# A change to a kernel

A Trainium2 kernel in Tile. Each change is traced through the code before it is run; then its result is given, and at the end why.

## The inputs

From the reference program:

~~~python
D_MODEL = 1024
BATCH = 1
SEQ = 512
DEPTH = 1
MEM_LEN = 256
CONV_CH = 512
CONV_GROUPS = 8
CONV_WIDTH = 3
MOBA_HEADS = 8
MOBA_HEAD_DIM = 64
MOBA_WIDTH = MOBA_HEADS * MOBA_HEAD_DIM
MOBA_BLOCK = 256
MOBA_TOPK = 3
MOBA_QCHUNK = 16
MEM_HEADS = 4
MEM_HEAD_DIM = 128
MEM_WIDTH = MEM_HEADS * MEM_HEAD_DIM
N_BRANCH = 3
IN_SPLITS = [CONV_CH, CONV_CH, CONV_CH, MOBA_WIDTH, MOBA_WIDTH, MOBA_WIDTH, MEM_WIDTH,
             D_MODEL, D_MODEL, D_MODEL]
IN_COLS = sum(IN_SPLITS)
D_FF = 2816
FFN_CONV_WIDTH = 3
EPS = 1e-6
kernel_name = "hybrid_gated_conv_moba_memxattn_block"
_drawn_inputs = setup_inputs
def setup_inputs(seed: int = 0) -> dict:
    key = jax.random.key(seed)
    ks = jax.random.split(key, 24)
    nrm = lambda k, shape, scale: jax.random.normal(k, shape, jnp.float32) * scale
    D = D_MODEL
    return {
        "x": nrm(ks[0], (BATCH, SEQ, D), 1.0),
        "mem": nrm(ks[1], (BATCH, MEM_LEN, D), 1.0),
        "g_mix": 1.0 + nrm(ks[2], (D,), 0.02),
        "w_in": nrm(ks[3], (D, IN_COLS), D ** -0.5),
        "b_gate": nrm(ks[4], (N_BRANCH * D,), 0.02),
        "conv_w": nrm(ks[5], (CONV_WIDTH, CONV_CH), CONV_WIDTH ** -0.5),
        "conv_b": nrm(ks[6], (CONV_CH,), 0.02),
        "moba_q_gain": 1.0 + nrm(ks[7], (MOBA_HEAD_DIM,), 0.02),
        "moba_k_gain": 1.0 + nrm(ks[8], (MOBA_HEAD_DIM,), 0.02),
        "g_mem": 1.0 + nrm(ks[9], (D,), 0.02),
        "w_mem_kv": nrm(ks[10], (D, 2 * MEM_WIDTH), D ** -0.5),
        "memq_gain": 1.0 + nrm(ks[11], (MEM_HEAD_DIM,), 0.02),
        "memk_gain": 1.0 + nrm(ks[12], (MEM_HEAD_DIM,), 0.02),
        "w_br_conv": nrm(ks[13], (CONV_CH, D), CONV_CH ** -0.5),
        "w_br_moba": nrm(ks[14], (MOBA_WIDTH, D), MOBA_WIDTH ** -0.5),
        "w_br_mem": nrm(ks[15], (MEM_WIDTH, D), MEM_WIDTH ** -0.5),
        "w_o": nrm(ks[16], (D, D), D ** -0.5),
        "g_ffn": 1.0 + nrm(ks[17], (D,), 0.02),
        "w_up": nrm(ks[18], (D, 2 * D_FF), D ** -0.5),
        "ffn_conv_w": nrm(ks[19], (FFN_CONV_WIDTH, D_FF), FFN_CONV_WIDTH ** -0.5),
        "ffn_conv_b": nrm(ks[20], (D_FF,), 0.02),
        "w_down": nrm(ks[21], (D_FF, D), D_FF ** -0.5),
    }
def setup_inputs(seed=0):
    import zlib
    import numpy as np
    out = dict(_drawn_inputs(seed))
    spreads = {}
    factors = {'g_mix': 2.931,
     'b_gate': 8.0,
     'conv_b': 21.052,
     'moba_q_gain': 25.127,
     'moba_k_gain': 30.624,
     'g_mem': 8.0,
     'memq_gain': 8.0,
     'memk_gain': 8.0,
     'g_ffn': 14.063,
     'ffn_conv_b': 19.57}
    for name, (base, spread) in spreads.items():
        noise = np.random.default_rng([zlib.crc32(name.encode()), seed]).standard_normal(out[name].shape)
        drawn = base * np.exp(spread * noise) if base else spread * noise
        out[name] = __import__('jax').numpy.asarray(drawn.astype(out[name].dtype))
    for name, factor in factors.items():
        out[name] = (out[name] * factor).astype(out[name].dtype)
    return out
~~~

## The kernel

This version passes the check below.

~~~python
from contextlib import ExitStack
import concourse.bass as bass
import concourse.bass_isa as bass_isa
import concourse.tile as tile
from concourse import mybir
from concourse._compat import with_exitstack
F32 = mybir.dt.float32
FR = mybir.dt.float32r
AF = mybir.ActivationFunctionType
ALU = mybir.AluOpType
RED = bass_isa.ReduceOp
AX = mybir.AxisListType
P = 128
S = 512
D = 1024
KD = D // P
ML = 256
NF = 22
EPS = 1e-6
NEG = -3.0e38
LOOK = 2
AHEAD = 5
NWARM = 16
FAST = frozenset(range(6, 21))
LEAD = 7
SPILL = (14, 15, 16, 17)
PLAN = """
x0 c0 c1 x1 c2 x2 q0 q1 x0 c0 c1 Q0 x1 c2 Q1 c3 x3 x4 q2 c4 x2 q1 c3 Q2 q3 x5 x6 c5 q4 x7 x3 Q3
x4 q2 c4 Q4 q3 x5 Q5 q5 q6 q7 x6 c5 Q6 q4 x7 q5 q6 q7 m0 m1 m2 m3 c6 m4 m5 m6 m7 R0 R0 m0 R0 R0
m1 R0 c7 m2 m3 c6 R0 R0 R0 R0 R0 m4 m5 m6 m7 c7 n0 n1 n2 n3 Q7 Q7 c8 c8 n4 n5 n6 n7 s0 s1 K0 K1
c9 c9 s2 s3 N0 c10 h0 N0 c10 N0 h0 N0 h0 N0 K2 c11 h1 c11 N0 h1 h1 K3 c12 h2 c12 N0 h2 N0 h2 N0
K0 K1 V0 V1 c13 h3 c13 h3 h3 V2 V3 K2 K3 c14 h4 c14 h4 h4 V4 V5 c15 h5 c15 h5 h5 V6 V7 N0 c16 h6
c16 h6 h6 C0 h7 h7 h7
"""
VEC = {}
_c = 0
for _n, _w in (
    ("g_mix", 8), ("g_mem", 8), ("g_ffn", 8), ("b_gate", 24),
    ("conv_w", 12), ("conv_b", 4),
    ("q_gain", 1), ("k_gain", 1), ("mq_gain", 1), ("mk_gain", 1),
    ("f_w", 66), ("f_b", 22),
):
    VEC[_n] = (_c, _w)
    _c += _w
NVEC = _c
T_B, T_C, T_X, T_Q, T_K, T_V, T_QM, T_G = 0, 4, 8, 12, 16, 20, 24, 28
def weight_units():
    u = []
    def inner(m, c, nk):
        u.extend((m, k, c) for k in range(nk))
    def outer(m, cs, nk):
        u.extend((m, k, c) for k in range(nk) for c in cs)
    outer("w_in", range(T_QM, T_QM + 4), KD)
    for c in range(4):
        inner("w_mem_kv", c, KD)
    outer("w_mem_kv", range(4, 8), KD)
    for c in range(4):
        for t in (T_C, T_X, T_B):
            inner("w_in", t + c, KD)
    for p in range(4):
        if p == 3:
            outer("w_in", range(T_V, T_V + 4), KD)
        inner("w_in", T_Q + p, KD)
        inner("w_in", T_K + p, KD)
    for g, m, ahead in ((0, "w_br_conv", 0), (2, "w_br_mem", 0), (1, "w_br_moba", AHEAD)):
        n = max(ahead, 1)
        for j in range(n):
            inner("w_in", T_G + 8 * g + j, KD)
        for j in range(8):
            inner(m, j, 4)
            if n + j < 8:
                inner("w_in", T_G + 8 * g + n + j, KD)
    outer("w_o", range(4), KD)
    for c in range(4, 8):
        inner("w_o", c, KD)
    outer("w_up", (0, NF, 1, NF + 1), KD)
    for f in range(2, NF):
        if f in FAST:
            for ks in (range(4), range(4, KD)):
                for c in (f, NF + f):
                    u.extend(("w_up", k, c) for k in ks)
        else:
            inner("w_up", f, KD)
            inner("w_up", NF + f, KD)
    outer("w_down", range(4), NF)
    for c in range(4, 8):
        inner("w_down", c, NF)
    return u
def piece_sizes(n):
    s = [2, 2, 4]
    while sum(s) < n:
        s.append(min(8, n - sum(s)))
    return s
@with_exitstack
def layer_kernel(ctx: ExitStack, tc: tile.TileContext, xT, memT, vecs, ws, outT):
    nc = tc.nc
    units = weight_units()
    sizes = piece_sizes(len(units))
    cp = ctx.enter_context(tc.tile_pool(name="cp", bufs=1))
    wp = ctx.enter_context(tc.tile_pool(name="wp", bufs=3))
    tp = ctx.enter_context(tc.tile_pool(name="tp", bufs=8))
    ps = ctx.enter_context(tc.tile_pool(name="ps", bufs=1, space=bass.MemoryType.PSUM))
    hp = ctx.enter_context(tc.tile_pool(name="hp", bufs=16))
    mp = ctx.enter_context(tc.tile_pool(name="mp", bufs=8))
    ctx.enter_context(tc.manual_schedule(engines={mybir.EngineType.PE}))
    mid = ctx.enter_context(ExitStack())
    cm = mid.enter_context(tc.tile_pool(name="cm", bufs=1))
    count = [0]
    def nm(s):
        count[0] += 1
        return f"{s}_{count[0]}"
    tmps = [0]
    def tmp(n=S, dt=F32):
        i = tmps[0]
        if i is not None:
            tmps[0] = (i + 1) % 10
            if i >= 8:
                return cm.tile([P, n], dt, tag="tmp", name=nm("tmp"), bufs=2)
        return tp.tile([P, n], dt, tag="tmp", name=nm("tmp"), bufs=8)
    PSB = {"acc": 4, "s": 2, "m": 2}
    def bank(tag="acc"):
        return ps.tile([P, 512], F32, tag=tag, name=nm(tag), bufs=PSB[tag])
    warm = cm.tile([P, ML], FR, name="warm")
    nc.vector.memset(warm.bitcast(F32), 0.0)
    vec = cp.tile([P, NVEC], F32, name="vec")
    nc.scalar.dma_start(vec, vecs)
    def V(name, i=0):
        c = VEC[name][0] + i
        return vec[:, c : c + 1]
    nc.scalar.preload_act_table_set("natural_log_exp_and_others")
    eps = cp.tile([P, 1], F32, name="eps")
    nc.vector.memset(eps, EPS)
    half_b = cp.tile([P, 24], F32, name="half_b")
    tasks = []
    clock = [0]
    def spawn(gen, delay=0):
        tasks.append([clock[0] + delay, gen])
    def advance():
        clock[0] += 1
        for t in list(tasks):
            if t[0] <= clock[0]:
                try:
                    t[0] = clock[0] + next(t[1])
                except StopIteration:
                    tasks.remove(t)
    st = {"u": 0, "left": 0, "off": 0, "loaded": 0, "dram": 0, "cut": 0, "use": 0, "n": 0, "look": 0}
    raws, cuts = {}, {}
    def load_piece():
        i = st["loaded"]
        if i >= len(sizes):
            return
        n = sizes[i]
        raw = wp.tile([P, 8 * P], F32, tag="raw", name=nm("raw"), bufs=3)
        d0 = st["dram"]
        nc.sync.dma_start(
            raw[:, : n * P], ws[d0 : d0 + n * P * P].rearrange("(p c) -> p c", p=P)
        )
        st["dram"] = d0 + n * P * P
        raws[i] = raw
        st["loaded"] = i + 1
    def cut_steps():
        i = st["cut"]
        if i >= len(sizes):
            return
        while st["loaded"] <= i:
            load_piece()
        m = sizes[i] * P
        raw = raws.pop(i)
        hi = wp.tile([P, 8 * P], FR, tag="hi", name=nm("hi"), bufs=3)
        lo = wp.tile([P, 8 * P], FR, tag="lo", name=nm("lo"), bufs=3)
        nc.scalar.activation(hi[:, :m], raw[:, :m], AF.Copy)
        st["cut"] = i + 1
        yield
        nc.vector.tensor_sub(lo[:, :m], raw[:, :m], hi[:, :m].bitcast(F32))
        cuts[i] = (hi, lo)
    def cut_piece():
        for _ in cut_steps():
            pass
    def take(want, n=1):
        for i in range(n):
            assert units[st["u"] + i] == want[i], (units[st["u"] + i], want[i])
        if st["left"] == 0:
            i = st["use"]
            st["use"] = i + 1
            while st["cut"] <= min(i + st["look"], len(sizes) - 1):
                cut_piece()
            while st["loaded"] < min(st["cut"] + 2, len(sizes)):
                load_piece()
            cuts.pop(i - 1, None)
            st["left"], st["off"] = sizes[i], 0
        assert st["left"] >= n
        hi, lo = cuts[st["use"] - 1]
        o = st["off"] * P
        st["off"] += n
        st["left"] -= n
        st["u"] += n
        return hi[:, o : o + n * P], lo[:, o : o + n * P]
    def passed(n):
        st["n"] += n
        while st["n"] >= 4:
            st["n"] -= 4
            advance()
    def mm3(out, l, r, start, stop):
        nc.tensor.matmul(out, l[0], r[0], start=start, stop=False)
        nc.tensor.matmul(out, l[1], r[0], start=False, stop=False)
        nc.tensor.matmul(out, l[0], r[1], start=False, stop=stop)
    def split_steps(dst, src, scale=None):
        hi, lo = dst
        if scale is None:
            nc.scalar.activation(hi, src, AF.Copy)
            yield
            nc.vector.tensor_sub(lo, src, hi.bitcast(F32))
        else:
            nc.scalar.activation(hi, src, AF.Copy, scale=scale)
            yield
            nc.vector.scalar_tensor_tensor(
                lo, src, scale, hi.bitcast(F32), op0=ALU.mult, op1=ALU.subtract
            )
    def split(dst, src, scale=None):
        for _ in split_steps(dst, src, scale):
            pass
    def proj_inner(mat, col, rhs, tag="acc"):
        out = bank(tag)
        nk = len(rhs)
        for k in range(nk):
            mm3(out, take([(mat, k, col)]), rhs[k], k == 0, k == nk - 1)
            if k < nk - 1:
                passed(1)
        return out
    def proj_outer(mat, cols, rhs, tags):
        outs = [bank(t) for t in tags]
        nk = len(rhs)
        for k in range(nk):
            for o, c in zip(outs, cols):
                mm3(o, take([(mat, k, c)]), rhs[k], k == 0, k == nk - 1)
            if k < nk - 1:
                passed(len(cols))
        return outs
    def small(n):
        return tp.tile([P, n], F32, tag=f"ty{n}", name=nm("ty"), bufs=6)
    def fold(dst, src, op):
        nc.vector.tensor_reduce(
            dst, src.rearrange("p (b i) -> p b i", i=32), axis=AX.X, op=op, apply_transpose=True
        )
    def spread(dst, src):
        n = src.shape[-1]
        nc.vector.transpose(
            dst.rearrange("p (b i) -> p b i", i=32),
            src.unsqueeze(2).to_broadcast([src.shape[0], n, 32]),
        )
    def join_steps(part, op, width=P, act=True):
        def shift(n):
            swap = small(part.shape[-1])
            for a in range(0, P, n):
                dst, src = swap[a : a + n, :], part[a ^ n : (a ^ n) + n, :]
                if act:
                    nc.scalar.activation(dst, src, AF.Copy)
                else:
                    nc.vector.tensor_copy(dst, src)
            return swap
        if width == P:
            swap = shift(64)
            yield
            nc.vector.tensor_tensor(part, part, swap, op=op)
            yield
        swap = shift(32)
        yield
        nc.vector.tensor_tensor(part, part, swap, op=op)
    def join(part, op, width=P):
        for _ in join_steps(part, op, width):
            pass
    def root_steps(w, v):
        s = small(v.shape[-1])
        nc.scalar.activation(s, v, AF.Ln, bias=eps)
        nc.scalar.activation(s, s, AF.Exp, scale=-0.5)
        yield
        nc.vector.scalar_tensor_tensor(w, v, EPS, s, op0=ALU.add, op1=ALU.mult)
        yield
        nc.vector.scalar_tensor_tensor(w, w, -0.5, s, op0=ALU.mult, op1=ALU.mult)
        yield
        nc.vector.scalar_tensor_tensor(w, w, 1.5, s, op0=ALU.add, op1=ALU.mult)
    def inv_root(v):
        w = small(v.shape[-1])
        for _ in root_steps(w, v):
            pass
        return w
    def row_steps(out, w, mean):
        part = small(mean.shape[-1] // 32)
        fold(part, mean, ALU.add)
        yield
        yield from join_steps(part, ALU.add, act=False)
        yield
        yield from root_steps(w, part)
        yield
        spread(out, w)
    def head_norm(q, gain, wait):
        n = q.shape[-1]
        sq = tmp()[:, :n]
        nc.scalar.activation(sq, q, AF.Square, scale=P ** -0.5)
        part = small(n // 32)
        fold(part, sq, ALU.add)
        join(part, ALU.add)
        r = inv_root(part)
        yield wait
        rows = tmp()[:, :n]
        spread(rows, r)
        nc.vector.scalar_tensor_tensor(q, q, gain, rows, op0=ALU.mult, op1=ALU.mult)
    yp = mid.enter_context(tc.tile_pool(name="yp", bufs=8))
    att = mid.enter_context(ExitStack())
    vp = att.enter_context(tc.tile_pool(name="vp", bufs=8))
    sp = att.enter_context(tc.tile_pool(name="sp", bufs=2))
    start = ExitStack()
    start.enter_context(
        tc.manual_schedule(
            engines={
                mybir.EngineType.DVE, mybir.EngineType.Activation, mybir.EngineType.SP
            }
        )
    )
    xr, mraw, xs = [], [], []
    def load_x(k):
        xr.append(mp.tile([P, S], F32, tag="mj", name=nm("xr")))
        nc.sync.dma_start(xr[k], xT[:, k, :])
    def load_mem(k):
        mr = vp.tile([P, 2, ML], F32, tag="v", name=nm("mr"))
        nc.sync.dma_start(mr, memT[:, k : k + 2, :])
        mraw.extend([mr[:, 0, :], mr[:, 1, :]])
    for step in "xwwxwxxwxxwxxmwmmm":
        if step == "x":
            load_x(len(xr))
        elif step == "w":
            load_piece()
        else:
            load_mem(len(mraw))
    ss_x = vp.tile([P, S], F32, tag="v", name="ss_x")
    rb = cm.tile([P, S], F32, name="rb")
    spots = [("st", 9)] * 8 + [("ph", 4)] * 3 + [("pl", 4)] * 3 + [("S", 2)] * 2
    spots = iter(spots)
    def spot():
        tag, n = next(spots)
        return sp.tile([P, 1280 if tag == "S" else S], FR, tag=tag, name=nm("xs"), bufs=n)[:, :S]
    junk = bank("s")
    for _ in range(NWARM):
        nc.tensor.matmul(junk[:, :ML], warm[:, :P], warm, start=True, stop=True)
    ss_m = sp.tile([P, ML], F32, tag="mb", name="ss_m", bufs=2)
    rmb = sp.tile([P, ML], F32, tag="mb", name="rmb", bufs=2)
    rmw = cp.tile([P, 8], F32, name="rmw")
    rmcol = cp.tile([P, 2], F32, name="rmcol")
    qacc = [bank("acc") for _ in range(4)]
    mh, hx, qm_n, kk, km, vm = ([] for _ in range(6))
    def x_split(k):
        xs.append((spot(), spot()))
        yield from split_steps(xs[k], xr[k], V("g_mix", k))
    def m_split(k):
        t = yp.tile([P, 2 * ML], FR, tag="yb", name=nm("mh"), bufs=8)
        mh.append((t[:, :ML], t[:, ML:]))
        yield from split_steps(mh[k], mraw[k], V("g_mem", k))
    def x_square(k):
        t = tmp() if k else ss_x
        nc.scalar.activation(t, xr[k], AF.Square, scale=D ** -0.5)
        yield
        if k:
            nc.vector.tensor_add(ss_x, ss_x, t)
    def m_square(k):
        t = tmp()[:, :ML] if k else ss_m
        nc.scalar.activation(t, mraw[k], AF.Square, scale=D ** -0.5)
        if k:
            nc.gpsimd.tensor_add(ss_m, ss_m, t)
        yield
    def q_scale(i):
        q = yp.tile([P, S], F32, tag="yr", name=nm("qmn"), bufs=7)
        nc.vector.tensor_mul(q, qacc[i], rb)
        qm_n.append(q)
        yield
    def h_steps(k):
        hl = tuple(hp.tile([P, S], FR, tag="h", name=nm("h")) for _ in range(2))
        nc.vector.scalar_tensor_tensor(
            xr[k], xr[k], V("g_mix", k), rb, op0=ALU.mult, op1=ALU.mult
        )
        yield
        hx.append(hl)
        yield from split_steps(hl, xr[k])
    def qm(k):
        for c in range(4):
            if k == KD - 1 and c == 2:
                yield
            mm3(qacc[c], take([("w_in", k, T_QM + c)]), xs[k], k == 0, k == KD - 1)
        yield
    def mem_k(c):
        acc = bank("s" if c < 2 else "acc")
        for k in range(KD):
            mm3(acc[:, :ML], take([("w_mem_kv", k, c)]), mh[k], k == 0, k == KD - 1)
        kk.append(tmp()[:, :ML])
        yield
        nc.scalar.activation(kk[c], acc[:, :ML], AF.Copy)
    vacc = []
    def mem_v(k):
        if k == 0:
            vacc.extend(bank("acc") for _ in range(2))
        w = take([("w_mem_kv", k, 4 + c) for c in range(4)], 4)
        for t in range(2):
            l = tuple(a[:, t * P : (t + 1) * P] for a in mh[k])
            mm3(vacc[t], l, w, k == 0, k == KD - 1)
        yield
    first = []
    def conv_c(i):
        first.append(proj_inner("w_in", T_C, xs))
        yield
    begin = {
        "x": x_split, "m": m_split, "q": x_square, "n": m_square, "h": h_steps,
        "c": lambda i: cut_steps(), "Q": qm, "K": mem_k, "V": mem_v, "C": conv_c, "s": q_scale,
        "R": lambda i: row_steps(rb, small(16), ss_x), "N": lambda i: row_steps(rmb, rmw, ss_m),
    }
    steps = {}
    for step in PLAN.split():
        if step not in steps:
            steps[step] = begin[step[0]](int(step[1:]))
        next(steps[step], None)
    st["look"] = LOOK
    start.close()
    nc.vector.tensor_scalar_mul(
        half_b, vec[:, VEC["b_gate"][0] : VEC["b_gate"][0] + 24], 0.5
    )
    def mem_values():
        for a in range(4):
            r = slice(32 * a, 32 * a + 32)
            nc.scalar.activation(rmcol[r, :], rmw[r, a:8:4], AF.Copy)
        for t in range(2):
            hl = tuple(vp.tile([P, S], FR, tag="v", name=nm("vm")) for _ in range(2))
            split(hl, vacc[t], rmcol[:, t : t + 1])
            vm.append(hl)
        yield 1
    spawn(mem_values(), 1)
    def mem_key(i):
        t = vp.tile([P, 2 * ML], FR, tag="v", name=nm("km"))
        hl = (t[:, :ML], t[:, ML : 2 * ML])
        km.append(hl)
        nc.vector.tensor_mul(kk[i], kk[i], rmb)
        yield from head_norm(kk[i], V("mk_gain"), 2)
        split(hl, kk[i])
    for i in range(4):
        spawn(mem_key(i), 2 + 4 * i)
    y_mem = []
    def mem_head(i):
        qh = (
            sp.tile([P, S], FR, tag="st", name=nm("qmh"), bufs=9),
            sp.tile([P, S], FR, tag="st", name=nm("qml"), bufs=9),
        )
        yield from head_norm(qm_n[i], V("mq_gain"), 4)
        split(qh, qm_n[i])
        yield 4
        sb = sp.tile([P, 1280], F32, tag="S", name=nm("S"), bufs=2)
        for t in range(2):
            acc = bank("s")
            l = tuple(a[:, t * P : (t + 1) * P] for a in km[i])
            mm3(acc, l, qh, True, True)
            nc.scalar.activation(sb[:, t * S : (t + 1) * S], acc, AF.Copy)
        mx = tmp()
        nc.vector.tensor_max(mx, sb[:, :S], sb[:, S : 2 * S])
        mb = sp.tile([P, S], F32, tag="mb", name=nm("mb"), bufs=2)
        nc.gpsimd.partition_all_reduce(mb, mx, P, RED.max)
        pr = []
        for t in range(2):
            a = sb[:, t * S : (t + 1) * S]
            nc.vector.tensor_sub(a, a, mb)
            nc.scalar.activation(a, a, AF.Exp, scale=128.0 ** -0.5)
            hl = tuple(
                sp.tile([P, S], FR, tag=g, name=nm(g), bufs=4) for g in ("ph", "pl")
            )
            split(hl, a)
            pr.append(hl)
        nc.vector.tensor_add(mx, sb[:, :S], sb[:, S : 2 * S])
        part = small(16)
        fold(part, mx, ALU.add)
        join(part, ALU.add)
        nc.vector.reciprocal(part, part)
        yield 6
        acc = bank("m")
        for t in range(2):
            l = tuple(a[:, i * P : (i + 1) * P] for a in vm[t])
            mm3(acc, l, pr[t], t == 0, t == 1)
        y = yp.tile([P, S], F32, tag="yr", name=nm("ymem"), bufs=7)
        s = tmp()
        spread(s, part)
        nc.vector.tensor_mul(y, acc, s)
        y_mem.append(y)
    for i in range(4):
        spawn(mem_head(i), 1 + 7 * i)
    def conv3(u, w, b):
        t = tmp()
        nc.scalar.activation(t, u[:, 0:S], AF.Identity, bias=b, scale=w[0])
        nc.vector.scalar_tensor_tensor(t, u[:, 1 : S + 1], w[1], t, op0=ALU.mult, op1=ALU.add)
        nc.vector.scalar_tensor_tensor(t, u[:, 2 : S + 2], w[2], t, op0=ALU.mult, op1=ALU.add)
        return t
    y_conv = []
    for c in range(4):
        src = xs if c == 0 else hx
        cc = tmp()
        if c == 0:
            nc.vector.tensor_mul(cc, first[0], rb)
            nc.vector.tensor_mul(cc, cc, rb)
        else:
            nc.scalar.activation(cc, proj_inner("w_in", T_C + c, src), AF.Copy)
        passed(1)
        acc = proj_inner("w_in", T_X + c, src)
        u = tp.tile([P, S + 2], F32, tag="u", name=nm("u"), bufs=2)
        nc.gpsimd.memset(u[:, 0:2], 0.0)
        nc.vector.tensor_mul(u[:, 2 : S + 2], acc, cc)
        t = conv3(u, [V("conv_w", 4 * i + c) for i in range(3)], V("conv_b", c))
        passed(1)
        acc = proj_inner("w_in", T_B + c, src)
        if c == 0:
            nc.vector.tensor_mul(t, t, rb)
        nc.vector.tensor_mul(t, acc, t)
        hl = tuple(yp.tile([P, S], FR, tag="yb", name=nm("yc"), bufs=8) for _ in range(2))
        split(hl, t)
        y_conv.append(hl)
        passed(1)
    qkn = [[None, None] for _ in range(4)]
    def halves(j):
        return slice(64 * j, 64 * j + 64), slice(64 - 64 * j, 128 - 64 * j)
    def pair(p):
        part = small(32)
        for i, first in enumerate((T_Q, T_K)):
            t = mp.tile([P, S], F32, tag="mj", name=nm("qkn"))
            qkn[p][i] = t
            acc = proj_inner("w_in", first + p, hx)
            nc.scalar.activation(t, acc, AF.Copy)
            sq = tmp()
            nc.scalar.activation(sq, acc, AF.Square, scale=64.0 ** -0.5)
            fold(part[:, 16 * i : 16 * i + 16], sq, ALU.add)
            passed(1)
        join(part, ALU.add, 64)
        r = inv_root(part)
        for i, gain in enumerate(("q_gain", "k_gain")):
            rows = tmp()
            spread(rows, r[:, 16 * i : 16 * i + 16])
            t = qkn[p][i]
            nc.vector.scalar_tensor_tensor(t, t, V(gain), rows, op0=ALU.mult, op1=ALU.mult)
    vt = []
    def values():
        accs = [bank("acc") for _ in range(4)]
        for k in range(KD):
            w = take([("w_in", k, T_V + c) for c in range(4)], 4)
            for t in range(4):
                l = tuple(a[:, t * P : (t + 1) * P] for a in hx[k])
                mm3(accs[t], l, w, k == 0, k == KD - 1)
            if k < KD - 1:
                passed(4)
        for t in range(4):
            tiles = []
            for i in range(2):
                w = vp.tile([P, S], FR, tag="v", name=nm("v"))
                vw = w.rearrange("p (q b c) -> p q b c", q=2, b=4)
                src = accs[t][:, 256 * i : 256 * i + 256]
                src = src.rearrange("p (q j c) -> p q j c", q=2, j=2)
                with tc.high_priority():
                    split((vw[:, :, 0:4:3, :], vw[:, :, 1:3, :]), src)
                tiles.append(w)
            vt.append(tiles)
        passed(4)
    OFF = (0, 512, 896, 1152)
    pairs, qs = {}, {}
    def moba_head(h):
        p, j = divmod(h, 2)
        own, oth = halves(j)
        kn = qkn[p][1][own, :]
        if j == 0:
            qs[p] = tuple(
                sp.tile([P, S], FR, tag="st", name=nm(n), bufs=9)
                for n in ("qh", "ql", "qh", "ql")
            )
            split(qs[p][:2], qkn[p][0])
            for a, b in zip(qs[p][:2], qs[p][2:]):
                for dst, src in (
                    (b[own, :], a[oth, :]), (b[oth, :], a[oth, :]), (a[oth, :], a[own, :])
                ):
                    nc.sync.dma_start(dst.bitcast(F32), src.bitcast(F32))
        q_hi, q_lo = qs[p][2 * j : 2 * j + 2]
        k2 = sp.tile([P, S], FR, tag="st", name=nm("k2"), bufs=9)
        nc.scalar.activation(k2[own, :], kn, AF.Copy)
        nc.vector.tensor_sub(k2[oth, :], kn, k2[own, :].bitcast(F32))
        yield 5
        sb = sp.tile([P, 1280], F32, tag="S", name=nm("S"), bufs=2)
        for t in range(4):
            q0 = min(P * t, 256)
            n = S - q0
            acc = bank("s")
            l = k2[:, t * P : (t + 1) * P]
            nc.tensor.matmul(acc[:, :n], l, q_hi[:, q0:], start=True, stop=False)
            nc.tensor.matmul(acc[:, :n], l, q_lo[:, q0:], start=False, stop=True)
            w = S - P * t
            nc.scalar.activation(sb[:, OFF[t] : OFF[t] + w], acc[:, n - w : n], AF.Copy)
            dg = sb[:, OFF[t] : OFF[t] + P]
            nc.gpsimd.affine_select(
                dg, dg, pattern=[[1, P]], compare_op=ALU.is_ge, fill=NEG,
                base=0, channel_multiplier=-1,
            )
            if t == 1:
                yield 1
        mx = tmp()
        nc.vector.tensor_copy(mx[:, 0:P], sb[:, 0:P])
        nc.vector.tensor_max(mx[:, P:], sb[:, P:S], sb[:, OFF[1] : OFF[1] + 384])
        for t in (2, 3):
            c = slice(P * t, S)
            nc.vector.tensor_max(mx[:, c], mx[:, c], sb[:, OFF[t] : OFF[t] + S - P * t])
        mb = sp.tile([P, S], F32, tag="mb", name=nm("mb"), bufs=2)
        nc.gpsimd.partition_all_reduce(mb, mx, P, RED.max)
        acc = None
        for t in range(4):
            w = S - P * t
            q0 = min(P * t, 256)
            n = S - q0
            a = sb[:, OFF[t] : OFF[t] + w]
            nc.vector.tensor_sub(a, a, mb[:, P * t :])
            nc.scalar.activation(a, a, AF.Exp, scale=0.125)
        for t in range(4):
            w = S - P * t
            q0 = min(P * t, 256)
            n = S - q0
            a = sb[:, OFF[t] : OFF[t] + w]
            hl = tuple(
                sp.tile([P, S], FR, tag=g, name=nm(g), bufs=4) for g in ("ph", "pl")
            )
            if w < n:
                for b in hl:
                    nc.gpsimd.memset(b[:, : n - w].bitcast(F32), 0.0)
            split(tuple(b[:, n - w : n] for b in hl), a)
            if t > 0:
                c = slice(P * t, S)
                nc.vector.tensor_add(sb[:, c], sb[:, c], a)
            if t == 3:
                part = small(16)
                fold(part, sb[:, :S], ALU.add)
                join(part, ALU.add)
                nc.vector.reciprocal(part, part)
            if t in (1, 3):
                yield 6 if t == 1 else 1
            else:
                last = hl
                continue
            if acc is None:
                acc = bank("m")
            for i, x in ((t - 1, last), (t, hl)):
                c0 = 256 * (p % 2) + P * j
                l = vt[i][p // 2][:, c0 : c0 + P]
                i0 = min(P * i, 256)
                for b in x:
                    nc.tensor.matmul(
                        acc[:, i0:], l, b[:, : S - i0],
                        start=i == 0 and b is x[0], stop=i == 3 and b is x[1],
                    )
        if j == 0:
            y = yp.tile([P, S], F32, tag="yr", name=nm("ym"), bufs=7)
            pairs[p] = (y, tmp())
        y, lt = pairs[p]
        nc.scalar.activation(y[own, :], acc[oth, :], AF.Copy)
        nc.vector.tensor_add(y[own, :], y[own, :], acc[own, :])
        spread(lt[own, :], part[own, :])
        if j == 1:
            nc.vector.tensor_mul(y, y, lt)
    for p in range(4):
        if p == 3:
            values()
        pair(p)
        if p == 0:
            for h in range(8):
                spawn(moba_head(h), 11 + 76 * h // 10)
    merged = [None] * 8
    def gate(g, j, z):
        acc = proj_inner("w_in", T_G + 8 * g + j, hx)
        i = 8 * g + j
        nc.scalar.activation(z, acc, AF.Tanh, bias=half_b[:, i : i + 1], scale=0.5)
        passed(1)
    def branch(g, mat, y, last=None, zs=()):
        zs = list(zs)
        for j in range(8):
            if len(zs) == 0:
                zs.append(tmp())
                gate(g, 0, zs[0])
            z = zs[j]
            acc = proj_inner(mat, j, y)
            if merged[j] is None:
                merged[j] = mp.tile([P, S], F32, tag="mj", name=nm("mj"))
                nc.vector.scalar_tensor_tensor(
                    merged[j], z, 1.0, acc, op0=ALU.add, op1=ALU.mult
                )
            else:
                nc.vector.scalar_tensor_tensor(z, z, 1.0, acc, op0=ALU.add, op1=ALU.mult)
                nc.vector.tensor_add(merged[j], merged[j], z)
            if last is not None:
                last(j)
            passed(1)
            if len(zs) < 8:
                zs.append(tmp())
                gate(g, len(zs) - 1, zs[-1])
    def split_y(src):
        out = []
        for a in src:
            hl = tuple(yp.tile([P, S], FR, tag="yb", name=nm("yb"), bufs=8) for _ in range(2))
            split(hl, a)
            out.append(hl)
        return out
    branch(0, "w_br_conv", y_conv)
    branch(2, "w_br_mem", split_y(y_mem))
    zs = []
    for j in range(AHEAD):
        zs.append(yp.tile([P, S], F32, tag="yr", name=nm("z"), bufs=7) if j < 3 else tmp())
        gate(1, j, zs[j])
    while tasks:
        advance()
    y_moba = split_y([pairs[p][0] for p in range(4)])
    att.close()
    op = mid.enter_context(tc.tile_pool(name="op", bufs=16))
    xres = op.tile([P, KD, S], F32, tag="xres", name="xres", bufs=1)
    nc.sync.dma_start(xres, xT)
    mg = []
    def merged_done(j):
        hl = tuple(op.tile([P, S], FR, tag="mg", name=nm("mg")) for _ in range(2))
        split(hl, merged[j], 0.5)
        mg.append(hl)
    branch(1, "w_br_moba", y_moba, merged_done, zs)
    x2, h2 = [], []
    ss_2 = yp.tile([P, S], F32, tag="yr", name="ss_2", bufs=7)
    dp = ctx.enter_context(tc.tile_pool(name="dp", bufs=1, space=bass.MemoryType.DRAM))
    x2d = dp.tile([KD, P, S], F32, name="x2d")
    md = {f: dp.tile([P, S], F32, name=f"md{f}") for f in SPILL}
    def residual(acc, k):
        x = mp.tile([P, S], F32, tag="mj", name=nm("x2"))
        nc.vector.tensor_add(x, acc, xres[:, k, :])
        hl = tuple(hp.tile([P, S], FR, tag="h", name=nm("h2")) for _ in range(2))
        split(hl, x, V("g_ffn", k))
        nc.sync.dma_start(x2d[k], x)
        x2.append(x)
        h2.append(hl)
        if k == 0:
            nc.scalar.activation(ss_2, x, AF.Square, scale=D ** -0.5)
        else:
            sq = tmp()
            nc.scalar.activation(sq, x, AF.Square, scale=D ** -0.5)
            nc.vector.tensor_add(ss_2, ss_2, sq)
    for k, acc in enumerate(proj_outer("w_o", range(4), mg, ["acc"] * 4)):
        residual(acc, k)
    for c in range(4, 8):
        residual(proj_inner("w_o", c, mg, tag="s"), c)
    mid.close()
    tmps[0] = None
    H = S // 2
    KH = KD // 2
    fm = ctx.enter_context(tc.tile_pool(name="fm", bufs=NF - 8 - len(SPILL), reuse_waits="tile"))
    fast = ExitStack()
    fs = fast.enter_context(tc.tile_pool(name="fs", bufs=1, reuse_waits="tile"))
    r2b = fs.tile([P, 2 * S], F32, tag="sx", name="r2b", bufs=3)[:, :S]
    mf = {}
    def taps(f):
        return [V("f_w", NF * i + f) for i in range(3)], V("f_b", f)
    up = ExitStack()
    up.enter_context(
        tc.manual_schedule(
            engines={
                mybir.EngineType.DVE, mybir.EngineType.Activation, mybir.EngineType.SP,
                mybir.EngineType.Pool,
            }
        )
    )
    steps = []
    jobs = {}
    now = [-1]
    def at(i, job):
        jobs.setdefault(max(i, now[0] + 1), []).append(job)
    def later(gen, wait=1):
        def go():
            if next(gen, "end") is None:
                at(now[0] + 1, go)
        if wait:
            at(now[0] + wait, go)
        else:
            go()
    assert st["left"] == 0 and st["cut"] == st["use"] + 2 and st["loaded"] == st["cut"] + 2
    base = st["cut"]
    done = {-1}
    PLACES = 6
    ends = [-1, -1, -1, -1, 3, 7]
    wanted = []
    cutn = [0]
    n_up = 2 * (NF - 2) + 2
    def load_next():
        while st["loaded"] - base < n_up:
            i = st["loaded"]
            m = i - base
            if m % 2 == 0:
                pool, before, bufs = fs, m - 4 if m > 4 else -1, 2
            else:
                pool, before, bufs = wp, {3: -1, 5: -1, 7: 0, 9: 1}.get(m, m - 8), 1
                if m % 8 == 3:
                    pool = fs
            if before not in done:
                break
            if pool is fs:
                tag = ("ra", "rb")[m % 2]
                raw = fs.tile([P, 8 * P], F32, tag=tag, name=nm(tag), bufs=bufs)
                d0 = st["dram"]
                nc.sync.dma_start(raw, ws[d0 : d0 + 8 * P * P].rearrange("(p c) -> p c", p=P))
                st["dram"] = d0 + 8 * P * P
                raws[i] = raw
                st["loaded"] = i + 1
            else:
                load_piece()
    def raw_done(i):
        done.add(i)
        load_next()
    def place(n):
        i = cutn[0]
        cutn[0] = i + 1
        pool = fs if i % PLACES in (1, 2, 3) else wp
        return tuple(
            pool.tile([P, 8 * P], FR, tag=t, name=nm(t), bufs=3)[:, :n] for t in ("hi", "lo")
        )
    def cut_at(first, last, src, raw=None, by_dma=False, lead=LEAD, known=None):
        out = []
        def high():
            a = src()
            n = a.shape[-1]
            out.extend(place(n))
            nc.scalar.activation(out[0], a, AF.Copy)
            if not by_dma:
                return
            nc.scalar.activation(out[1], a, AF.Copy, scale=-1.0)
            for c in range(0, n, 4 * P):
                c = slice(c, c + 4 * P)
                nc.gpsimd.dma_start(out[1][:, c], a[:, c], accum_op=ALU.add)
            if raw is not None:
                raw_done(raw)
        def low():
            nc.vector.tensor_sub(out[1], src(), out[0].bitcast(F32))
            if raw is not None:
                raw_done(raw)
        def put(h):
            if known:
                known(h)
            at(h, high)
            if not by_dma:
                at(h + 1, low)
        wanted.append((first - lead, last, put))
        return out
    def cut_raw(i, first, last, by_dma=False, lead=LEAD):
        return cut_at(first, last, lambda: raws[base + i], i, by_dma, lead)
    def put_cuts():
        h = 0
        for early, last, put in sorted(wanted, key=lambda w: w[0]):
            h = max(h, early, ends[-PLACES] + 1)
            ends.append(last)
            put(h)
    def blocks(hl, k, n=1):
        return tuple(a[:, k * P : (k + n) * P] for a in hl)
    accs = []
    def outer_step(w, k, i):
        def go():
            if not accs:
                accs.extend(bank("acc") for _ in range(4))
            for j in (i, i + 1):
                mm3(accs[j], blocks(w, 4 * (k % 2) + j), h2[k], k == 0, k == KD - 1)
        return go
    at(0, lambda: nc.scalar.preload_act_table_set("natural_log_exp_and_others"))
    for i in range(4):
        w = list(cuts.pop(base - 2 + i)) if i < 2 else cut_raw(i - 2, 4 * i, 4 * i + 3, lead=8)
        for k in (2 * i, 2 * i + 1):
            for j in (0, 2):
                steps.append((outer_step(w, k, j), None))
    chain = row_steps(r2b, small(16), ss_2)
    def factors(n):
        for _ in range(n):
            next(chain, None)
    at(0, lambda: factors(6))
    at(1, lambda: factors(9))
    hn = [None] * KD
    def norm(k):
        nc.vector.scalar_tensor_tensor(
            x2[k], x2[k], V("g_ffn", k), r2b, op0=ALU.mult, op1=ALU.mult
        )
    def norm_split(k):
        hn[k] = tuple(hp.tile([P, S], FR, tag="h", name=nm("hn")) for _ in range(2))
        split(hn[k], x2[k])
    for k in range(KD):
        at(2 + k // 2, lambda k=k: norm(k))
        at(max(6 + k // 2, 2 * k + 2), lambda k=k: norm_split(k))
    def taps_of(f, u, b):
        ws, bias = taps(f)
        t = tmp()
        nc.scalar.activation(t, u[:, 0:S], AF.Identity, bias=bias, scale=ws[0])
        yield
        yield
        for i in (1, 2):
            nc.vector.scalar_tensor_tensor(
                t, u[:, i : S + i], ws[i], t, op0=ALU.mult, op1=ALU.add
            )
        yield
        nc.scalar.activation(t, t, AF.Silu)
        yield
        yield
        gate_up(f, b, t)
    def gate_up(f, b, t):
        if f in SPILL:
            nc.vector.tensor_mul(t, b, t)
            nc.sync.dma_start(md[f], t)
            mf[f] = None
            return
        n = sum(m is not None for m in mf.values())
        pool, tag = (fm, "mf") if n < NF - 8 - len(SPILL) else (mp, "mj")
        m = pool.tile([P, S], F32, tag=tag, name=nm("mf"))
        nc.vector.tensor_mul(m, b, t)
        mf[f] = m
    us = [tp.tile([P, S + 2], F32, tag="u", name=nm("u"), bufs=2) for _ in range(2)]
    for u in us:
        nc.gpsimd.memset(u[:, 0:2], 0.0)
    def padded():
        us.append(us.pop(0))
        return us[-1]
    def first_pairs():
        for f in range(2):
            u, b = padded(), tmp()
            nc.vector.tensor_mul(u[:, 2 : S + 2], accs[2 * f], r2b)
            nc.vector.tensor_mul(b, accs[2 * f + 1], r2b)
            later(taps_of(f, u, b), 0)
    at(16, first_pairs)
    sums = [[] for _ in range(4)]
    raw_sums = {}
    def sum_rows(k):
        if k % 2 == 0:
            raw_sums[k] = [tmp() for _ in range(4)]
        top, low, c = x2[k], x2[k + KH], slice(H * (k % 2), H * (k % 2) + H)
        t1, t2, t3, t4 = (r[:, c] for r in raw_sums[k & ~1])
        nc.vector.tensor_sub(t1, top[:, H:], top[:, :H])
        nc.vector.tensor_sub(t2, low[:, H:], t1)
        yield
        nc.vector.tensor_sub(t3, low[:, H:], top[:, H:])
        nc.vector.tensor_sub(t4, low[:, :H], t2)
    def sum_split(k, n):
        hl = tuple(fs.tile([P, S], FR, tag="t", name=nm("t"), bufs=16) for _ in range(2))
        split(hl, raw_sums[k][n])
        sums[n].extend(tuple(a[:, H * i : H * i + H] for a in hl) for i in range(2))
    for k in range(KH):
        later_at = 24 + 8 * (k // 2) + 2 * (k % 2)
        at(later_at, lambda k=k: later(sum_rows(k), 0))
    for k in range(0, KH, 2):
        for n in range(4):
            at(28 + 4 * k + n, lambda k=k, n=n: sum_split(k, n))
    def rows(k0, c0):
        return [tuple(a[:, c0 : c0 + H] for a in hn[k]) for k in range(k0, k0 + KH)]
    def plain_pair(f):
        tags = ("acc", "acc") if f % 2 else ("s", "m")
        ws, bias = taps(f)
        box = {}
        def mms(w, h, j):
            def go():
                if j == 0:
                    box[h] = bank(tags[h])
                for k in (2 * j, 2 * j + 1):
                    mm3(box[h], blocks(w, k), hn[k], k == 0, k == KD - 1)
            return go
        def conv():
            acc, t = box[0], tmp()
            box["t"] = t
            nc.scalar.activation(t, acc, AF.Identity, bias=bias, scale=ws[2])
            yield
            for i in (1, 2):
                nc.vector.scalar_tensor_tensor(
                    t[:, i:], acc[:, : S - i], ws[2 - i], t[:, i:], op0=ALU.mult, op1=ALU.add
                )
            yield
            nc.scalar.activation(t, t, AF.Silu)
        for h in range(2):
            s = len(steps)
            by_dma = f < min(FAST) and (h == 1 or f < 4)
            w = cut_raw(2 * (f - 2) + 2 + h, s, s + 3, by_dma, LEAD + 4 if by_dma else LEAD)
            after = (lambda: later(conv(), 0), lambda: gate_up(f, box[1], box["t"]))[h]
            for j in range(4):
                steps.append((mms(w, h, j), after if j == 3 else None))
    def product(out, w, o, r, first):
        for k in range(KH):
            l = blocks(w, o + k)
            for x, (a, b) in enumerate(((l[0], r[k][0]), (l[1], r[k][0]), (l[0], r[k][1]))):
                nc.tensor.matmul(
                    out[:, :H], a, b, start=first and k == 0 and x == 0,
                    stop=k == KH - 1 and x == 2, skip_group_check=not first,
                )
    def fast_head(f):
        tags = ("acc",) * 4 if f % 2 else ("s", "m", "s", "m")
        s = len(steps)
        i1 = 2 * (f - 2) + 2
        n = KH * P
        q = {}
        def sums_1():
            r1, r2 = raws[base + i1], raws[base + i1 + 1]
            q["sx"] = fs.tile([P, 2 * n], F32, tag="sx", name=nm("sx"), bufs=3)
            nc.vector.tensor_sub(q["sx"][:, n:], r1[:, :n], r1[:, n:])
            nc.gpsimd.dma_start(r1[:, n:], r2[:, n:], accum_op=ALU.add)
        def sums_2():
            nc.vector.tensor_sub(q["sx"][:, :n], raws[base + i1 + 1][:, n:], q["sx"][:, n:])
        def sums_at(h):
            at(h - 2, sums_1)
            at(h - 1, sums_2)
        wx = cut_at(s, s + 1, lambda: q["sx"], known=sums_at)
        w1 = cut_raw(i1, s + 2, s + 3, lead=LEAD - 1)
        def p6():
            q["y"], q["z"], q["x"], q["w"] = (bank(t) for t in tags)
            q["v"] = tmp()
            product(q["y"], wx, 0, sums[1], True)
        def p6_done():
            nc.scalar.activation(q["v"][:, :H], q["y"][:, :H], AF.Copy)
        def p1_done():
            v = q["v"]
            nc.vector.tensor_add(v[:, H:], q["x"][:, :H], v[:, :H])
            nc.vector.tensor_add(v[:, :H], q["z"][:, :H], v[:, H:])
        def p5_done():
            q["b"] = tmp()
            nc.vector.tensor_add(q["b"][:, H:], q["w"][:, :H], q["v"][:, :H])
        steps.extend((
            (p6, p6_done),
            (lambda: product(q["z"], wx, KH, sums[2], True), None),
            (lambda: product(q["x"], w1, 0, rows(0, 0), True), p1_done),
            (lambda: product(q["w"], w1, KH, sums[0], True), p5_done),
        ))
        return q
    def fast_tail(f, q):
        t = len(steps)
        i2 = 2 * (f - 2) + 3
        n = KH * P
        def sums_4():
            sx = q["sx"]
            nc.vector.tensor_sub(sx[:, :n], raws[base + i2][:, :n], sx[:, :n])
        w2 = cut_raw(i2, t, t + 1, by_dma=True, lead=LEAD + 3)
        w4 = cut_at(t + 2, t + 2, lambda: q["sx"][:, :n], known=lambda h: at(h - 2, sums_4))
        def p4_done():
            nc.vector.tensor_add(q["b"][:, :H], q["z"][:, :H], q["v"][:, H:])
            q["u"] = padded()
        def p2_done():
            nc.scalar.activation(q["u"][:, 2 : H + 2], q["x"][:, :H], AF.Copy)
        def p3_done():
            nc.vector.tensor_add(q["u"][:, H + 2 :], q["w"][:, :H], q["v"][:, H:])
            later(taps_of(f, q["u"], q["b"]), 0)
        steps.extend((
            (lambda: product(q["z"], w2, KH, sums[3], False), p4_done),
            (lambda: product(q["x"], w2, 0, rows(KH, 0), False), p2_done),
            (lambda: product(q["w"], w4, 0, rows(KH, H), False), p3_done),
        ))
    tail = None
    for f in range(2, NF - 1):
        this = (f, fast_head(f)) if f in FAST else plain_pair(f)
        if tail:
            fast_tail(*tail)
        tail = this
    if tail:
        fast_tail(*tail)
    assert NF - 1 not in FAST and cutn[0] == 0
    end = len(steps)
    last = [cut_raw(n_up - 2 + i, end + 4 * i, end + 4 * i + 3) for i in range(2)]
    put_cuts()
    load_next()
    while jobs or now[0] < end - 1:
        now[0] += 1
        for job in jobs.pop(now[0], ()):
            job()
        if now[0] < end:
            go, after = steps[now[0]]
            go()
            if after:
                after()
    up.close()
    fast.close()
    i = base + n_up - 2
    cuts.update({i: tuple(last[0]), i + 1: tuple(last[1])})
    st.update(u=st["u"] + 8 * (2 * NF - 2), use=i, cut=i + 2, look=1)
    conv_acc = proj_inner("w_up", NF - 1, hn, tag="s")
    ws_, bias = taps(NF - 1)
    t = tmp()
    nc.scalar.activation(t, conv_acc, AF.Identity, bias=bias, scale=ws_[2])
    for i in (1, 2):
        nc.vector.scalar_tensor_tensor(
            t[:, i:], conv_acc[:, : S - i], ws_[2 - i], t[:, i:], op0=ALU.mult, op1=ALU.add
        )
    nc.scalar.activation(t, t, AF.Silu)
    gate_up(NF - 1, proj_inner("w_up", 2 * NF - 1, hn, tag="m"), t)
    st["look"] = LOOK
    fd = ctx.enter_context(tc.tile_pool(name="fd", bufs=2 * NF - 16, reuse_waits="tile"))
    mlp = []
    for f in SPILL:
        mf[f] = fd.tile([P, S], F32, tag="mf", name=nm("mf"), bufs=len(SPILL))
        nc.sync.dma_start(mf[f], md[f])
    for f in range(NF):
        pool, tag = (fd, "m") if f < NF - 8 else (hp, "h")
        hl = tuple(pool.tile([P, S], FR, tag=tag, name=nm("m")) for _ in range(2))
        split(hl, mf[f])
        mlp.append(hl)
    def stream(c):
        x = tmp()
        nc.sync.dma_start(x, x2d[c])
        return x
    def finish(acc, c, o, cols=slice(0, S)):
        nc.vector.tensor_add(o[:, cols], acc[:, cols], o[:, cols])
        nc.sync.dma_start(outT[c * P : (c + 1) * P, cols], o[:, cols])
    outs = [stream(c) for c in range(4)]
    for c, acc in enumerate(proj_outer("w_down", range(4), mlp, ["acc"] * 4)):
        finish(acc, c, outs[c])
    for c in range(4, 7):
        o = stream(c)
        finish(proj_inner("w_down", c, mlp, tag="s"), c, o)
    parts = [(bank(), slice(0, S // 2)), (bank(), slice(S // 2, S))]
    head = NF - 8
    o = stream(7)
    ws = []
    for k in range(NF):
        ws.append(take([("w_down", k, 7)]))
        if k < head:
            for acc, cols in parts:
                mm3(acc[:, cols], ws[k], tuple(a[:, cols] for a in mlp[k]), k == 0, False)
    for acc, cols in parts:
        for k in range(head, NF):
            mm3(acc[:, cols], ws[k], tuple(a[:, cols] for a in mlp[k]), False, k == NF - 1)
        finish(acc, 7, o, cols)
def kernel(**inputs):
    import numpy as np
    import concourse.bacc as bacc
    from concourse.bass_utils import run_bass_kernel_spmd
    a = {n: np.asarray(v) for n, v in inputs.items()}
    def chunks(v):
        return v.reshape(-1, P).T
    vec = np.concatenate(
        [
            chunks(a["g_mix"]), chunks(a["g_mem"]), chunks(a["g_ffn"]), chunks(a["b_gate"]),
            chunks(a["conv_w"].reshape(-1)), chunks(a["conv_b"]),
            np.tile(a["moba_q_gain"], 2)[:, None], np.tile(a["moba_k_gain"], 2)[:, None],
            a["memq_gain"][:, None], a["memk_gain"][:, None],
            chunks(a["ffn_conv_w"].reshape(-1)), chunks(a["ffn_conv_b"]),
        ],
        axis=1,
    )
    units = weight_units()
    ws = np.empty(len(units) * P * P, np.float32)
    pos = u = 0
    for n in piece_sizes(len(units)):
        dst = ws[pos : pos + n * P * P].reshape(P, n, P)
        for i in range(n):
            m, k, c = units[u + i]
            dst[:, i, :] = a[m][k * P : (k + 1) * P, c * P : (c + 1) * P]
        pos += n * P * P
        u += n
    def chan_major(v):
        return v[0].T.reshape(KD, P, -1).transpose(1, 0, 2)
    arrays = {
        "xT": chan_major(a["x"]), "memT": chan_major(a["mem"]), "vecs": vec, "ws": ws,
    }
    arrays = {n: np.ascontiguousarray(v) for n, v in arrays.items()}
    nc = bacc.Bacc("TRN2", target_bir_lowering=False, num_devices=1)
    args = [
        nc.dram_tensor(n, v.shape, mybir.dt.from_np(v.dtype), kind="ExternalInput").ap()
        for n, v in arrays.items()
    ]
    args.append(nc.dram_tensor("outT", (D, S), F32, kind="ExternalOutput").ap())
    with tile.TileContext(nc, schedule_with_timeline_sim=True) as tc:
        layer_kernel(tc, *args)
    r = run_bass_kernel_spmd(nc, [arrays], core_ids=[0])
    return np.ascontiguousarray(r.results[0]["outT"].T)[None]
~~~

## The check

Each version is built for the chip and then run in the instruction-level simulator with its race detector on. The run must end, and the outputs must be finite and agree with the reference within bounds. A version can fail by a data race, a semaphore race, a deadlock, NaN or inf, wrong values, a read of memory that it has not written, or a refusal by the build. The simulator fills memory that was never written with NaN and refuses most reads of bytes that still belong to an earlier tile. Tile gives a tile its slot at its first write; tiles of one tag take their slots in the order in which the code first writes them, while other ready work may be reordered; a deadlock over slots is found when the kernel is built.

## Change 1, to the kernel above

~~~diff
--- before.py
+++ after.py
@@ -21,7 +21,7 @@
 LOOK = 2
 AHEAD = 5
 NWARM = 16
-FAST = frozenset(range(6, 21))
+FAST = frozenset(range(5, 21))
 LEAD = 7
 SPILL = (14, 15, 16, 17)
 PLAN = """
@@ -780,7 +780,7 @@
     base = st["cut"]
     done = {-1}
     PLACES = 6
-    ends = [-1, -1, -1, -1, 3, 7]
+    ends = [-1, 3, 7, -1, -1, -1]
     wanted = []
     cutn = [0]
     n_up = 2 * (NF - 2) + 2
@@ -812,7 +812,7 @@
     def place(n):
         i = cutn[0]
         cutn[0] = i + 1
-        pool = fs if i % PLACES in (1, 2, 3) else wp
+        pool = wp if i % PLACES < 3 else fs
         return tuple(
             pool.tile([P, 8 * P], FR, tag=t, name=nm(t), bufs=3)[:, :n] for t in ("hi", "lo")
         )
@@ -940,11 +940,11 @@
         split(hl, raw_sums[k][n])
         sums[n].extend(tuple(a[:, H * i : H * i + H] for a in hl) for i in range(2))
     for k in range(KH):
-        later_at = 24 + 8 * (k // 2) + 2 * (k % 2)
+        later_at = 20 + 6 * (k // 2) + 2 * (k % 2)
         at(later_at, lambda k=k: later(sum_rows(k), 0))
     for k in range(0, KH, 2):
         for n in range(4):
-            at(28 + 4 * k + n, lambda k=k, n=n: sum_split(k, n))
+            at(24 + 3 * k + n, lambda k=k, n=n: sum_split(k, n))
     def rows(k0, c0):
         return [tuple(a[:, c0 : c0 + H] for a in hn[k]) for k in range(k0, k0 + KH)]
     def plain_pair(f):
@@ -971,7 +971,7 @@
             nc.scalar.activation(t, t, AF.Silu)
         for h in range(2):
             s = len(steps)
-            by_dma = f < min(FAST) and (h == 1 or f < 4)
+            by_dma = f < min(FAST) and (h == 1 or f == 3)
             w = cut_raw(2 * (f - 2) + 2 + h, s, s + 3, by_dma, LEAD + 4 if by_dma else LEAD)
             after = (lambda: later(conv(), 0), lambda: gate_up(f, box[1], box["t"]))[h]
             for j in range(4):
~~~

### Trace

1. Hunks.
- `FAST` gains f=5, which now uses `fast_head` and `fast_tail`: banks acc×4, tags sx, ra, rb, raw, and its weight layout.
- `ends` seed becomes [-1,3,7,-1,-1,-1].
- `place`: i%6 in 0..2 takes `wp` hi/lo, 3..5 takes `fs`.
- `sum_rows` moves to steps 20, 22, 26, 28.
- `sum_split` moves to 24..27 and 30..33: tags t, tmp.
- `by_dma`: true for m=3,4,5,7 only (m = raw index).

2. Step map. Outer steps are 0..15. Plain f=2: 16..23, f=3: 24..31, f=4: 32..39. Head 5: 40..43, head 6: 44..47, tail 5: 48..50, head 7: 51..54. `weight_units` tests `f in FAST` for host and kernel alike, and the unit count is unchanged.

3. Cut times, from `h = max(h, early, ends[-PLACES] + 1)`. Listed as (early, last) → h.
- m0 (0,11) → 0; m1 (4,15) → 4; m2 (9,19) → 9; m3 (9,23) → 9.
- m4 (13,27) → 13; m5 (17,31) → 17; m6 (25,35) → 25; m7 (25,39) → 25.
- wx5 (33,41) → 33; w1 of 5, m8, (36,43) → 36; wx6 (37,45) → 37.
- w2 of 5, m9, (38,49): six back is m7, → 40.
- w1 of 6 (40,47): six back ends 41, → 42. w4 of 5 (43,50) → 44. wx7 (44,52) → 46.
Each h and h+1 precedes first use: 40<48, 43<44, 45<50, 47<51.

4. Does the seed match the slots? The three `wp` hi/lo slots hold piece base-3 (w_o, finished), base-2 (read through step 3) and base-1 (through step 7). Cuts 0,1,2 take `wp` at 0, 4, 9, after -1, 3, 7. Cuts 3..5 take fresh `fs` slots. Cut n shares its pool with n-6, and `ends[-PLACES]` places it after that reader, so three are live at most per pool. PE readers are traced before each new first write, which gives no slot cycle.

5. Is each raw loaded before `raws[base + i]` is read? m0 and m1 are preloaded. The first `load_next` loads m2 (ra), m3 (rb), m4 (ra), m5 (wp raw, third slot), then stops: m6 needs done 2.
- Step 1: done 0. Step 5: done 1.
- m2 is not by_dma now (h=0, f=2): high at 9, low at 10, done 2. This loads m6, then m7 (needs 0); m8 needs 4.
- Step 13: done 4 loads m8, then m9 (needs 1); m10 needs 6.
- Step 26: low of m6 loads m10, then m11 (needs 3, done at 9). m12 needs 8.
- `sums_1` of f=5 at 31 reads m8, m9: loaded. f=6 at 35 reads m10, m11: loaded.
- Step 37: done 8 loads m12, m13 (needs 5). f=7 `sums_1` at 44 finds them.
- Step 43: done 10 loads m14, m15 (needs 7). m17 needs 9, done at 40.

6. Raw slot reuse. wp raw holds m0, m1, m5, then m7, m9, m13 replace them after 0, 1, 5 are done. m17 replaces m9. Its last other reader, `sums_4` at h-2=42, is traced before m17 loads (m16 needs done 12, later). Tile orders the reuse behind all readers.

7. `sum_rows` reads `x2[k]` and `x2[k + KH]`, normed at steps 2..5, so 20 is late enough. Rows 0 run at 20, 21; rows 1 at 22, 23; the first split at 24 sees both halves of all four tiles. Rows 2 and 3 run at 26..29; the split starts at 30. `sums[n]` holds four entries by 33, and `product` first indexes it at 40.

8. Tag tmp, 8 slots, since `tmps[0] = None`. At 16: b0, b1, t0, t1. `taps_of` finishes at 21. Conv t of f=2 comes at 19 and is freed at 23. Four raw sums at 20 and 21 give 9 tiles named around 20 and 21. Does this close a cycle? t3 and t4 are first written at 21 on VectorE. Job order at 21: the two `taps_of` continuations and `sum_rows` were all queued during 20. The `taps_of` ones were queued for 20 during step 19; `sum_rows(0)` was registered up front, so it runs first at 20 and its continuation is first at 21.

9. Follow it. At 20: t1, t2 make 7 live (b0, b1, t0, t1, conv t, two sums). At 21 the continuation writes t3 (8th) and t4 (9th) before `gate_up(f, b, t)`. Timing check: yields at 16, 17, 18 (taps), 19 (Silu), 20, so `gate_up` runs at 21. The 9th tile needs a slot released by `nc.vector.tensor_mul(m, b, t)`, traced after `tensor_sub(t4, low[:, :H], t2)` on VectorE. The other holders are read at 23 or later, also by VectorE. The `up` region puts DVE under `tc.manual_schedule`. The Trainium skill, SBUF-side page PSUM — Partial Sum Buffer, states the VectorE queue is strict FIFO. In the old timing the sums began at 24, after these releases.

10. Later places. At 26 and 27: four sums, one older sum, conv t of f=3: 6 live, within 8. No new operand types appear; `fs` and `wp` tags are unchanged in size.

11. Forecast. With VectorE held in traced order, t4's write needs a ninth tmp slot that only later VectorE instructions release. That cycle is expected at build. How strictly `manual_schedule` holds order is not printed. No earlier fault was found.

Verdict before the run: it deadlocks (chance of passing: 17 in 100).

### Result

The version deadlocked.

~~~text
DeadlockException: Deadlock detected!
Tile ra_984_4867 (needed by I-4868, InstDMACopy from kernel.py::803) is waiting for a slot of tag 'ra' of pool 'fs' (bufs=2); all of that tag's slots are held by ra_941_4669, ra_947_4701.
Tile tmp_964_4783 (needed by I-4796, InstTensorTensor from kernel.py::937) is waiting for a slot of tag 'tmp' of pool 'tp' (bufs=8); all of that tag's slots are held by tmp_953_4731, tmp_954_4734, tmp_955_4736, tmp_956_4739, tmp_960_4778, tmp_961_4780, tmp_962_4781, tmp_963_4782.
If the tiles on a line above must be live at the same time, raise bufs= for their tag or give some of them another tag.
  line 1160, in kernel: with tile.TileContext(nc, schedule_with_timeline_sim=True) as tc:
~~~

## Trying a fix

Steps 8 and 9 found it: `tmp_964` is the ninth `tmp`, t4 at line 937, first written at step 21 ahead of both `gate_up` calls. The `ra_984` line follows, since that load waits on step 26's VectorE work. Starting `sum_rows` one step later supplies the release.

~~~diff
--- before.py
+++ after.py
@@ -941,5 +941,5 @@
         sums[n].extend(tuple(a[:, H * i : H * i + H] for a in hl) for i in range(2))
     for k in range(KH):
-        later_at = 20 + 6 * (k // 2) + 2 * (k % 2)
+        later_at = 21 + 6 * (k // 2) + 2 * (k % 2)
         at(later_at, lambda k=k: later(sum_rows(k), 0))
     for k in range(0, KH, 2):
~~~

At 21 the first two sums make seven live `tmp` tiles; both `gate_up` calls then free four before t3 and t4 at 22. Rows run at 21, 23, 27 and 29. The splits at 24 and 30 read t1, finished one step earlier; t3 finishes at 24 and 30, before its splits at 26 and 32. Around 27 at most six tiles are live. The remaining risk is a later fault hidden behind this deadlock, in the new cut order. Chance of passing: 85 in 100.

The patched version passed the check.

The run confirms that one later step is enough; the patched version was not run on a chip. It cures the fault for the check and gives up one step of the earlier start: the sums still begin three steps before the kernel's 24, and the splits keep their steps. The patch moves all four rows, though the message names only the t4 of the first. The change's cut order and slot hunks passed only together, so none is proven alone.

## Why change 1 failed

On an engine that `tc.manual_schedule` keeps in traced order, a first write that lacks a slot must not be traced ahead of every instruction that could release one, where all of those come later on that engine or wait for it. The rule comes from `bufs=8` on tag tmp and from DVE being in the `up` region's engine set. The starting kernel began the sums at 24, after both `gate_up` calls at 21.

On a chip. The build stops while the instructions are being ordered, so no program exists and nothing reaches a chip.

The trace in hindsight. Step 9 decided it. It rested on the unprinted `manual_schedule`, a doubt the deadlock settles here.

False steps, harmless to the verdict:
- Step 1, "rb": f=5 reads m8, which is tagged `ra`, and m9, which is tagged `raw`; `rb` holds m3 and m11.
- Step 3, "six back is m7, → 40": six back is m5 (last 31), so h=38. The following "42", "44", "46" are 40, 43, 44. In "43<44" the first use is also wrong: w1 of 6 is first read at 46, so the four checks are 38<48, 41<46, 44<50, 45<51.
- Step 5 inherits this: "`sums_1` at 44" is 42, "Step 43: done 10" is 41, "done at 40" is 38.
- Step 6, "h-2=42": 41.
- Step 10, "6 live": the last older sum is split first at 27, so the peak is 5.

To carry over. When jobs that allocate from a shared tag move earlier in a hand-ordered region, count the live tiles at each first write against `bufs`, using the order of jobs within the step. Check whether the releasing reader comes later on the same engine.
